# A change to a kernel

A Trainium2 kernel in Tile. Each change is traced through the code before it is run; then its result is given, and at the end why.

## The inputs

From the reference program:

~~~python
D_MODEL = 1024
BATCH = 1
SEQ = 256
DEPTH = 1
N_BRANCH = 4
BRANCH_WIDTH = 512
RWKV_HEADS = 8
RWKV_HEAD_DIM = BRANCH_WIDTH // RWKV_HEADS
RWKV_DECAY_RANK = 64
RWKV_ICL_RANK = 64
RWKV_VALUE_RANK = 32
RWKV_GATE_RANK = 128
RWKV_LNX_EPS = 64e-5
HGRN_HEADS = 4
HGRN_HEAD_DIM = BRANCH_WIDTH // HGRN_HEADS
MLSTM_HEADS = 4
MLSTM_HEAD_DIM = BRANCH_WIDTH // MLSTM_HEADS
CHUNK = 64
LRU_BLOCKS = 8
LRU_BLOCK_DIM = BRANCH_WIDTH // LRU_BLOCKS
LRU_C = 8.0
CONV_WIDTH = 4
N_EXPERTS = 32
TOP_K = 4
D_EXPERT = 1024
SWIGLU_LIMIT = 7.0
SWIGLU_ALPHA = 1.702
EXPERT_BLOCK = 128
D_PLE = 256
LN_EPS = 1e-5
NORM_EPS = 1e-6
DEEPNORM_ALPHA = (2 * DEPTH) ** 0.25
DEEPNORM_BETA = (8 * DEPTH) ** -0.25
RWKV_SPLITS = (BRANCH_WIDTH, BRANCH_WIDTH, BRANCH_WIDTH, RWKV_DECAY_RANK, RWKV_ICL_RANK, RWKV_GATE_RANK)
RWKV_COLS = 3 * BRANCH_WIDTH + RWKV_DECAY_RANK + RWKV_ICL_RANK + RWKV_GATE_RANK
HGRN_COLS = 4 * BRANCH_WIDTH
MLSTM_COLS = 4 * BRANCH_WIDTH + 2 * MLSTM_HEADS
~~~

The reference program's inputs, by name, type and shape:

~~~text
x: float32 [1, 256, 1024]
p: float32 [1, 1, 256, 256]
w_in_first: float32 [1024, 11016]
w_in_rest: float32 [0, 1024, 11048]
rwkv_mu: float32 [1, 1792]
rwkv_w0: float32 [1, 512]
rwkv_w2: float32 [1, 64, 512]
rwkv_a0: float32 [1, 512]
rwkv_a2: float32 [1, 64, 512]
rwkv_v0: float32 [0, 512]
rwkv_v2: float32 [0, 32, 512]
rwkv_g2: float32 [1, 128, 512]
rwkv_k_k: float32 [1, 512]
rwkv_k_a: float32 [1, 512]
rwkv_r_k: float32 [1, 8, 64]
rwkv_lnx_g: float32 [1, 512]
rwkv_lnx_b: float32 [1, 512]
hgrn_lower_bounds: float32 [1, 512]
hgrn_norm_w: float32 [1, 512]
mlstm_conv_w: float32 [1, 4, 1024]
mlstm_conv_b: float32 [1, 1024]
mlstm_i_bias: float32 [1, 4]
mlstm_f_bias: float32 [1, 4]
mlstm_norm_w: float32 [1, 512]
lru_conv_w: float32 [1, 4, 512]
lru_conv_b: float32 [1, 512]
lru_wx: float32 [1, 8, 64, 64]
lru_bx: float32 [1, 8, 64]
lru_wa: float32 [1, 8, 64, 64]
lru_ba: float32 [1, 8, 64]
lru_lambda: float32 [1, 512]
w_branch: float32 [1, 4, 512, 1024]
w_out: float32 [1, 1024, 1024]
ln1_g: float32 [1, 1024]
ln1_b: float32 [1, 1024]
router_w: float32 [1, 1024, 32]
router_b: float32 [1, 32]
expert_w_gu: float32 [1, 32, 1024, 2048]
expert_b_gu: float32 [1, 32, 2048]
expert_w_down: float32 [1, 32, 1024, 1024]
expert_b_down: float32 [1, 32, 1024]
ple_gate_w: float32 [1, 1024, 1024]
ple_proj_w: float32 [1, 256, 1024]
ln2_g: float32 [1, 1024]
ln2_b: float32 [1, 1024]
~~~

## The kernel

This version passes the check below. Parts that the changes do not touch are left out, as marked.

~~~python
import math
from contextlib import ExitStack
import numpy as np
import concourse.bass as bass
import concourse.tile as tile
from concourse import mybir
from concourse._compat import with_exitstack
F32 = mybir.dt.float32
F32R = mybir.dt.float32r
I32 = mybir.dt.int32
U32 = mybir.dt.uint32
AF = mybir.ActivationFunctionType
ALU = mybir.AluOpType
AX = mybir.AxisListType
PSUM = bass.MemoryType.PSUM
D = 1024
T = 256
W = 512
NE = 32
KT = D // 128
ALPHA = 2.0 ** 0.25
KAPPA = math.exp(-0.5)
CAP = 64
# ... lines 24 to 29 left out
    def cols(name, o, n=512):
        return [(name + str(i), [(o + 256 * i, 256)], (0, KT)) for i in range(n // 256)]
    def rows(name, o):
        return [(name + str(i), [(o, 512)], (4 * i, 4 * i + 4)) for i in range(2)]
# ... lines 34 to 41 left out
BLOCKS = _blocks()
BLK = {}
# ... lines 44 to 47 left out
WTOT = _o
PCN = [("mu", 14), ("w0", 4), ("a0", 4), ("kk", 4), ("ka", 4), ("rk", 4), ("hlb", 4), ("mcw", 32), ("mcb", 8),
       ("lcw", 16), ("lcb", 4), ("lbx", 4), ("lba", 4), ("lam", 4), ("ib", 1), ("fb", 1), ("l1g", 8), ("l1b", 8), ("rb", 1), ("hnw", 4), ("mnw", 4),
       ("lnxg", 4), ("lnxb", 4)]
PC = {}
# ... lines 53 to 56 left out
NPC = _o
RW = {}
# ... lines 59 to 62 left out
NRW = _o
CN = {}
# ... lines 65 to 69 left out
NCN = _o
KEPT = CN["bones"][0]
LEVELS = (0, 1, 2, 4, 8, 16, 32)
def _constants():
    c = np.zeros((128, NCN), np.float32)
    p = np.arange(128)
    def put(name, v):
        o, n = CN[name]
        c[:, o:o + n] = np.asarray(v, np.float32).reshape(128, n)
# ... lines 79 to 95 left out
    s, t = p[:, None] % 64, np.arange(64)[None, :]
    for i, b in enumerate(LEVELS):
        lv[:, i] = (s // b % 2 == 0) & (t // b == s // b + 1) if b else s == t
    return c, lv.reshape(128, -1)
AGE = 13
class Arena:
    G, B = 32, 2048 // 32
    def __init__(self, t, cols):
        self.t, self.n = t, cols // self.G
        self.used = np.zeros(self.n, bool)
        self.freed = np.zeros(self.n, np.int64)
        self.now, self.live, self.peak, self.tight, self.low = 1, {}, 0, False, False
    def get(self, shape, dt=F32):
        n = int(np.prod(shape[1:]))
        g = -(-n // self.G)
        if g > self.n:
            return None
        w = np.lib.stride_tricks.sliding_window_view(np.where(self.used, 1 << 60, self.freed), g).max(axis=1)
        if not self.tight:
            edge = np.flatnonzero(np.diff(np.concatenate([[True], self.used, [True]]).astype(int)))
            for a, b in edge.reshape(-1, 2):
                w[a:max(a, b - g + 1)] = [(b - a - g if v < self.now - AGE else v + (1 << 30)) for v in w[a:max(a, b - g + 1)]]
        if self.tight:
            B = self.B
            if g >= B:
                w = np.where(np.arange(len(w)) % B, 1 << 60, w)
            else:
                whole = np.repeat(~self.used[:self.n // B * B].reshape(-1, B).any(axis=1), B)
                whole = np.append(whole, np.zeros(self.n - len(whole), bool))
                w = w + np.where(np.lib.stride_tricks.sliding_window_view(whole, g).any(axis=1), 1 << 40, 0)
        if self.low:
            w = np.where(w < 1 << 60, w >> 40 << 40, w) + np.arange(len(w))
        o = int(np.argmin(w))
        if w[o] >= 1 << 60:
            return None
        self.used[o:o + g] = True
        self.peak = max(self.peak, int(self.used.sum()))
        ap = self.t[:shape[0], o * self.G:o * self.G + n]
        if dt != F32:
            ap = ap.bitcast(dt)
        if len(shape) > 2:
            d = " ".join("abcdef"[:len(shape) - 1])
            ap = ap.rearrange("p (%s) -> p %s" % (d, d), **dict(zip("abcdef", shape[1:])))
        self.live[id(ap)] = (o, g, shape, ap)
        return ap
    def blocks(self):
        return int((~self.used[:self.n // self.B * self.B].reshape(-1, self.B).any(axis=1)).sum())
    def free(self, *aps):
        for ap in aps:
            o, g, _, _ = self.live.pop(id(ap))
            self.used[o:o + g] = False
            self.freed[o:o + g] = self.now
            self.now += 1
class Slots:
    def __init__(self, pool, n):
        self.pool, self.idle, self.live = pool, list(range(n)), {}
    def get(self, dt):
        assert self.idle, "no slot"
        i = self.idle.pop(0)
        t = self.pool.tile([128, 2048], dt, name="slot%d" % i, tag="slot%d" % i)
        self.live[id(t)] = i, t
        return t
    def free(self, t):
        self.idle.append(self.live.pop(id(t))[0])
NSLOT = 14
LAG = 1
BY_POOL = ("v2", "hf0", "lx1", "lx3", "lg0", "lg1", "lg2", "lg3", "g1_0", "g1_2")
KEEP = (2, 2, 1)
PLE = (4, 5)
TOGETHER = 3
COLS = 52736 - NSLOT * 2048 - 1024 - 320 - 256
@with_exitstack
def hybrid_kernel(ctx: ExitStack, tc: tile.TileContext, xT, x, w_in, pc_d, rows_d, cn_d, lv_d, wa2, g2, lrub, w_br,
                  w_out, rw_d, w_gu, b_gu, w_dn, b_dn, pT, w_pg, w_pp, out, dbg=None):
    nc = tc.nc
    V, G, S, PE, SY = nc.vector, nc.gpsimd, nc.scalar, nc.tensor, nc.sync
    pool = ctx.enter_context(tc.tile_pool(name="sb", bufs=1))
    ar = Arena(pool.tile([128, COLS], F32, name="arena"), COLS)
    sl = Slots(ctx.enter_context(tc.tile_pool(name="sl", bufs=1)), NSLOT)
    more = []
    late, clock = [], [0]
    def al(shape, dt=F32):
        while True:
            for a in [ar] + [a for a, _ in more]:
                ap = a.get(shape, dt)
                if ap is not None:
                    return ap
            if not late:
                break
            release(late.pop(0)[1])
        t = sl.get(F32)
        more.append((Arena(t, 2048), t))
        return more[-1][0].get(shape, dt)
    def release(ap):
        if id(ap) in ar.live:
            ar.free(ap)
            return
        a, t = next(m for m in more if id(ap) in m[0].live)
        a.free(ap)
        if not a.live:
            more.remove((a, t))
            sl.free(t)
    def fr(*aps):
        for ap in aps:
            release(ap)
    def fr_later(*aps):
        late.extend((clock[0] + LAG, ap) for ap in aps)
    def tick():
        clock[0] += 1
        while late and late[0][0] <= clock[0]:
            release(late.pop(0)[1])
    ohp = ctx.enter_context(tc.tile_pool(name="ohp", bufs=2))
    dram = ctx.enter_context(tc.tile_pool(name="dram", bufs=1, space=bass.MemoryType.DRAM))
    psp = ctx.enter_context(tc.tile_pool(name="ps", bufs=1, space=PSUM))
    ctx.enter_context(tc.manual_schedule())
    banks, bank_of = list(range(8)), {}
    def bank():
        assert banks, "no bank"
        i = banks.pop(0)
        t = psp.tile([128, 512], F32, name="bank%d" % i, tag="bank%d" % i)
        bank_of[id(t)] = i, t
        return t
    def done_with(*ts):
        for t in ts:
            banks.append(bank_of.pop(id(t))[0])
    def flat(a):
        n = len(a.shape) - 1
        return a if n == 1 else a.rearrange({2: "p a b -> p (a b)", 3: "p a b c -> p (a b c)",
                                             4: "p a b c d -> p (a b c d)"}[n])
    def fetch(src, shape, dt=F32):
        t = al(shape, dt)
        SY.dma_start(flat(t) if len(src.shape) == 2 else t, src)
        return t
    def in_slot(t, shape):
        n = int(np.prod(shape[1:]))
        a = t[:, 0:n]
        return a if len(shape) == 2 else a.rearrange("p (a b) -> p a b", a=shape[1])
    xin = al([128, KT, T])
    xh_t, xl_t = sl.get(F32R), sl.get(F32R)
    xh, xl = in_slot(xh_t, [128, KT, T]), in_slot(xl_t, [128, KT, T])
    stream, place, ready = [], {}, {}
    st = {"next": 0, "out": 0, "ahead": 4, "slots": 1, "keep": 3}
    LATE = "br2_3"
    tails = [("dn", e, 512, 1) for e in (NE - 2, NE - 1)]
    def want(key, src, shape):
        stream.append((key, src, shape))
    def pump():
        while st["next"] < len(stream):
            key, src, shape = stream[st["next"]]
            if st["out"] >= st["ahead"]:
                break
            if key in tails:
                if len(sl.idle) < len(tails):
                    break
                for key, _, shape in stream[st["next"]:]:
                    t = sl.get(F32)
                    place[key] = (sl.free, t)
                    ready[key] = in_slot(t, shape)
                for cc, k, n in ((0, 0, 4), (256, 0, 2), (256, 2, 2)):
                    for key, src, _ in stream[st["next"]:]:
                        src = src.rearrange("p (k c) -> p k c", k=4)
                        SY.dma_start(ready[key][:, k:k + n, cc:cc + 256], src[:, k:k + n, cc:cc + 256])
                st["next"] = len(stream)
                break
            spare = ar.blocks() if ar.tight else 0
            if st["slots"] == 0 and spare + len(sl.idle) <= st["keep"]:
                break
            if len(sl.idle) > st["slots"]:
                t = sl.get(F32)
                place[key] = (sl.free, t)
# ... lines 266 to 289 left out
    def drop(key):
        f, t = place.pop(key)
        f(t)
        del ready[key]
        st["out"] -= 1
    def split(src, lo_eng=None):
        n = int(np.prod(src.shape[1:]))
        t = sl.get(F32R)
        hi, lo = t[:, 0:n], t[:, n:2 * n]
        if len(src.shape) == 3:
            hi, lo = (a.rearrange("p (a b) -> p a b", a=src.shape[1]) for a in (hi, lo))
        S.copy(hi, src)
        (lo_eng or V).tensor_sub(lo, src, hi)
        return t, hi, lo
    def mm3(o, a, b, first, last):
        PE.matmul(o, a[0], b[0], start=first, stop=False)
        PE.matmul(o, a[0], b[1], start=False, stop=False)
        PE.matmul(o, a[1], b[0], start=False, stop=last)
    units, posted = [], set()
    def unit(key, pre, mm, post, name=None, need=None):
        units.append((key, pre, mm, post, name, need))
    def want_block(n):
        o, c, k = BLK[n]
        want(n, w_in[:, o:o + k * c], [128, k, c])
# ... lines 314 to 335 left out
        def mm():
            t, hi, lo = v["w"]
            z = v["z"] = mate["z"] if half else bank()
            if mate is not None:
                mate["z"] = z
            o = z[:m, T * (half or 0):T * (half or 0) + T]
            for k in range(KT):
                mm3(o, (hi[:, k], lo[:, k]), (xh[:, k], xl[:, k]), k == 0, k == KT - 1)
            sl.free(t)
        def post():
            if half == 0:
                return
            z = v["z"]
            use(z if half else z[:m, :T])
            done_with(z)
        unit(key, pre, mm, post, name)
    def z_units(name, n, use):
        for c in range(n):
            key = name + str(c // 2)
            if c % 2 == 0:
                want_block(key)
            z_unit(key, (c % 2) * 128, 128, c % 2 == 1, lambda z, c=c: use(c, z), name + str(c))
# ... lines 358 to 363 left out
                def pre(k0=k0, key=key):
                    v["w", key, k0] = split(ready[key][:, k0:k0 + 2])
                    if k0:
                        drop(key)
                def mm(i=i, k0=k0, key=key):
                    t_, hi, lo = v.pop(("w", key, k0))
                    if i == 0 and k0 == 0:
                        v["z"] = [bank(), bank()]
                    for k in range(2):
                        kk = 4 * i + k0 + k
                        for t in range(2):
                            tt = slice(t * 128, t * 128 + 128)
                            mm3(v["z"][t], (xh[:, kk, tt], xl[:, kk, tt]), (hi[:, k], lo[:, k]), kk == 0, kk == KT - 1)
                    sl.free(t_)
                def post(i=i, k0=k0):
                    if i and k0:
                        for t in range(2):
                            use(t, v["z"][t])
                        done_with(*v["z"])
                unit(key, pre, mm, post, name if i and k0 else None)
    lz = {}
    def C(name):
        o, n = CN[name]
        return lz["cn"][:, o:o + n] if o < KEPT else lz["cn2"][:, o - KEPT:o - KEPT + n]
    def pcs(name, n):
        return lz["pc"][:, PC[name]:PC[name] + n]
    def P(name, i):
        return lz["pc"][:, PC[name] + i:PC[name] + i + 1]
    def col3(a, w):
        return a.rearrange("p (c o) -> p c o", o=1).to_broadcast([128, a.shape[1], w])
    def PB(name, n=4, w=256):
        return col3(pcs(name, n), w)
    def b4():
        return al([128, 4, 256])
    def hb(a, w=128):
        return col3(a, w)
    def hv(a, w=128):
        return a.rearrange("p (h v) -> p h v", v=w)
    def until(*names):
        while any(n not in posted for n in names):
            yield
    yhl = {}
    def new_y(n):
        t = sl.get(F32R)
        return t, in_slot(t, [128, 4, T]), t[:, 1024:2048].rearrange("p (c t) -> p c t", c=4)
# ... lines 409 to 427 left out
    def dump(name, ys):
        if dbg is not None and name in dbg:
            for t in range(2):
                SY.dma_start(dbg[name][t * 128:t * 128 + 128], ys[t])
    def rsqrt(a):
        G.tensor_tensor(a, a, lz["half"].to_broadcast(list(a.shape)), op=ALU.pow)
# ... lines 434 to 445 left out
        V.tensor_reduce(va, hv(y2, width), axis=AX.X, op=ALU.add)
# ... lines 447 to 452 left out
    Z = {}
    def dest(name):
        if name not in Z:
            Z[name] = b4()
        return Z[name]
    def shifted(z, i, o):
        m = P("mu", i)
        S.activation(o, z, AF.Copy, scale=Z["omu"][:, i:i + 1])
        V.scalar_tensor_tensor(o[:, 1:], z[:, :T - 1], m, o[:, 1:], op0=ALU.mult, op1=ALU.add)
    def use_xw(c, z):
        if c == 0:
            Z["omu"] = al([128, 14])
            V.tensor_scalar(Z["omu"], pcs("mu", 14), -1.0, 1.0, op0=ALU.mult, op1=ALU.add)
        Z["xw" + str(c)] = al([128, T])
        shifted(z, 12 + c, Z["xw" + str(c)])
# ... lines 468 to 471 left out
    def rwkv():
# ... lines 473 to 503 left out
        S.activation(eL, Lp, AF.Exp, scale=-KAPPA)
        yield
        S.activation(emL, Lp, AF.Exp, scale=KAPPA)
        S.activation(eLx, Lx, AF.Exp, scale=-KAPPA)
# ... lines 508 to 529 left out
        BK = in_slot(BK_t, [128, 4, 512]).rearrange("p c (n i s) -> p c n i s", n=4, i=2)
        AR_t = sl.get(F32)
        AR = in_slot(AR_t, [128, 4, 512]).rearrange("p c (n i s) -> p c n i s", n=4, i=2)
        def ch(t):
            return t.rearrange("p c (n s) -> p (c n) s", s=64)
        def pick(t, i):
            return t.rearrange("p c n i s -> p (c n) i s")[:, :, i, :]
# ... lines 537 to 556 left out
        MA, MR = [[al([128, 2, 4, 64]) for c in range(4)] for i in range(2)]
        rmask = C("rmask").rearrange("p (o s) -> p o s", o=1).to_broadcast([128, 4, 128])
        hn = [m.rearrange("p h n s -> p (h n) s") for m in MA]
        nbd = dram.tile([2, 32, 32, 32], F32, name="nbd")
# ... lines 561 to 563 left out
        def nb_out(c):
            for d in range(2):
                SY.dma_start(nbd[d, 8 * c:8 * c + 8].rearrange("b s t -> s b t"),
                             hn[c][32 * d:32 * d + 32, :, 32 * d:32 * d + 32])
# ... lines 568 to 584 left out
        NB = al([128, 32, 32])
# ... lines 586 to 603 left out
        VS = []
# ... lines 605 to 630 left out
        XT = al([128, 16, 32])
        G.tensor_copy(XT, X.rearrange("p i k -> p k i"))
        fr_later(NB, X, prd)
        for _ in tm:
# ... lines 635 to 637 left out
        YT = al([64, 32, 64])
        XQ = al([64, 32, 32])
        X11, Q = XQ[0:32], XQ[32:64]
        G.memset(YT[32:64, :, 0:32], 0.0)
        xtd = dram.tile([2, 32, 16, 2, 32], F32, name="xtd")
# ... lines 643 to 649 left out
        def heads(a, j):
            return a.rearrange("p (c j v) -> p c j v", c=4, j=2)[:, :, j]
        def pairs(p, j):
            return p[64 * j:64 * j + 64, 0:256].rearrange("p (c v) -> p c v", c=4)
        def akv_of(n):
            p = bank()
            for h in range(8):
                PE.matmul(pairs(p, h % 2)[:, h // 2], MA[h // 2][64:128, h % 2, n], VS[n][64:128, h * 64:h * 64 + 64],
                          start=True, stop=True)
            for j in range(2):
                S.copy(heads(VS[n][0:64], j), pairs(p, j))
            done_with(p)
# ... lines 662 to 688 left out
        def finish(t, y, r0):
            V.tensor_add(y, y, r0)
            fr(r0)
            yield from head_norm(y, 64e-5, 64, True)
            yA.append(y)
# ... lines 694 to 770 left out
        for _ in fin:
# ... lines 772 to 780 left out
    def use_tok(name, func):
        def use(t, z):
            if t == 0:
                Z[name] = al([128, 2, 512])
            S.activation(Z[name][:, t], z, func)
        return use
    z_tok("hi", use_tok("hi", AF.Copy))
    z_tok("hg", use_tok("hg", AF.Copy))
    def hgrn():
# ... lines 790 to 802 left out
        S.activation(ta, ta, AF.Exp, scale=-1.0)
        S.activation(tb, zf, AF.Exp, scale=-1.0)
        yield
        G.tensor_scalar_min(tb, tb, 1e18)
        S.activation(ta, ta, AF.Ln, bias=1.0)
        V.scalar_tensor_tensor(hP, zf, 0.0, ta, op0=ALU.min, op1=ALU.subtract)
# ... lines 809 to 812 left out
        S.activation(hk, zf, AF.Sigmoid, scale=-1.0)
# ... lines 814 to 826 left out
        def prods(b, k, q):
            p = bank()
            for t in range(2):
                for h in range(4):
                    o = slice((t * 4 + h) * 64, (t * 4 + h) * 64 + 64)
                    for g in range(2):
                        gg = slice(t * 128 + g * 64, t * 128 + g * 64 + 64)
                        PE.matmul(p[64 * g:64 * g + 64, o], k[:, h, gg], q[:, h, gg], start=True, stop=True)
            i = LEVELS.index(b)
            V.copy_predicated(near, lz["lv"][:, i:i + 1, :].to_broadcast([128, 8, 64]), hv(p, 64))
            done_with(p)
# ... lines 838 to 841 left out
            def two(a, i):
                return a.rearrange("p h (n two b) -> p (h n) two b", two=2, b=b)[:, :, i, :]
# ... lines 844 to 905 left out
        yield from to_channels(1, yB, "hnw")
    def conv(z, acc, w, nt, c, bias):
        S.activation(acc, z, AF.Identity, scale=P(w, 3 * nt + c), bias=P(bias, c))
        for j in range(3):
            d = 3 - j
            V.scalar_tensor_tensor(acc[:, d:], z[:, :T - d], P(w, j * nt + c), acc[:, d:], op0=ALU.mult, op1=ALU.add)
    def use_mif(z):
        i4 = Z["mif"] = al([36, T])
        S.activation(i4[0:4], z[0:4], AF.Identity, bias=lz["pc"][0:4, PC["ib"]:PC["ib"] + 1])
        S.activation(i4[32:36], z[32:36], AF.Identity, bias=lz["pc"][32:36, PC["fb"]:PC["fb"] + 1])
# ... lines 916 to 919 left out
    def use_mv(t, z):
        if t == 0:
            Z["mv"] = al([128, 2, 4, 129])
            G.memset(Z["mv"][:, :, :, 128:129], 1.0)
        S.copy(Z["mv"][:, t, :, 0:128], hv(z))
    z_tok("mv", use_mv)
    z_tok("mo", use_tok("mo", AF.Sigmoid))
    def mlstm():
# ... lines 928 to 983 left out
        SC = 128.0 ** -0.5
# ... lines 985 to 997 left out
        V.scalar_tensor_tensor(W1, hv(p), SC, W1, op0=ALU.mult, op1=ALU.mult)
# ... lines 999 to 1038 left out
        S.activation(lt[0], lt[0], AF.Exp, scale=-1.0)
# ... lines 1040 to 1088 left out
        S.activation(u1, u1, AF.Sqrt, scale=2.0)
# ... lines 1090 to 1111 left out
    ORD = (1, 2, 3, 0)
    sgs, M = {}, {}
    def gate_units(n, cs=range(8)):
        mate = {}
        for c in cs:
            key = "g%d%d" % (n, c // 2)
            if c % 2 == 0:
                want_block(key)
            def use(z, c=c):
                sg = sgs[n, c // 2] = al([128, 2, T])
                S.activation(sg, z.rearrange("p (a t) -> p a t", a=2), AF.Sigmoid)
            z_unit(key, (c % 2) * 128, 128, c % 2 == 1, use, "g%d_%d" % (n, c), half=c % 2, mate=mate)
# ... lines 1124 to 1130 left out
            def pre(d2=d2, key=key, v=v):
                v["w"] = split(ready[key][:, d2 % 2])
                if d2 % 2:
                    drop(key)
            def mm(d2=d2, v=v):
                t, hi, lo = v["w"]
                _, yh, yl = yhl[n]
                p = v["p"] = bank()
                for j in range(2):
                    for c in range(4):
                        o = slice((j * 4 + c) * 128, (j * 4 + c) * 128 + 128)
                        mm3(p[:, j * T:j * T + T], (hi[:, o], lo[:, o]), (yh[:, c], yl[:, c]), c == 0, c == 3)
                sl.free(t)
# ... lines 1144 to 1169 left out
    PARTS = [(0, 0, 512), (0, 512, 512), (1, 0, 512), (1, 512, 256), (1, 768, 256)]
    def out_units():
        v = {}
        def pre(d):
            v[d] = split(ready["wo%d" % (d // 2)][:, d % 2])
            if d % 2:
                drop("wo%d" % (d // 2))
        def mm(ds, parts, last):
            for t, o, n in parts:
                tt = slice(t * 128, t * 128 + 128)
                for d in ds:
                    _, hi, lo = v[d]
                    mh, ml = in_slot(M["h"], [128, 8, T])[:, d], in_slot(M["l"], [128, 8, T])[:, d]
                    if d == 0:
                        acc[t, o] = bank()
                    mm3(acc[t, o][:, 0:n], (mh[:, tt], ml[:, tt]), (hi[:, o:o + n], lo[:, o:o + n]), d == 0, d == 7)
            if last:
                for d in ds:
                    sl.free(v.pop(d)[0])
        def nothing():
            pass
# ... lines 1191 to 1207 left out
    def want_up(i):
        for half in ((0, 0), (1, 0), (0, 1), (1, 1)):
            c0 = half[0] * D + half[1] * 512
            for k in range(2):
                for e in (2 * i, 2 * i + 1):
                    want(("gu", e, c0, k), w_gu[e, c0 // 512, k], [128, 4, 512])
    def want_down(i):
        for j in range(2):
            for k in range(2):
                for e in (2 * i, 2 * i + 1):
                    want(("dn", e, j * 512, k), w_dn[e, j, k], [128, 4, 512])
        if i in PLE:
            j = PLE.index(i)
            for k in range(2):
                want(("pg", 0, j * 512, k), w_pg[j, k], [128, 4, 512])
            want(("pp", 0, j * 512, 0), w_pp[j], [128, 2, 512])
# ... lines 1224 to 1227 left out
    want_down(NE // 2 - 1)
    st["ahead"] = 2
    pump()
    lz["pc"] = fetch(pc_d, [128, NPC])
    lz["half"] = al([128, 1])
    G.memset(lz["half"], -0.5)
    lz["wa2"] = fetch(wa2, [128, W])
    st["ahead"] = 3
    pump()
    lz["cn"] = fetch(cn_d[:, 0:KEPT], [128, KEPT])
# ... lines 1238 to 1241 left out
    def step():
        for g in list(chains):
            if next(g, "end") == "end":
                chains.remove(g)
    L = len(units)
    for u in range(-2, L + 1):
        tick()
        pump()
        if u + 2 < L:
            units[u + 2][1]()
        if 0 <= u < L:
            need = units[u][5]
            while need is not None and not need():
                step()
            units[u][2]()
        if u >= 1:
            units[u - 1][3]()
            if units[u - 1][4]:
                posted.add(units[u - 1][4])
            if units[u - 1][4] == LATE:
                ar.tight = ar.low = True
                st["ahead"], st["slots"] = 1 << 30, 4
                lz["x1"] = [fetch(x[t * 128:t * 128 + 128], [128, D]) for t in range(2)]
                lz["rsup"] = ohp.tile([128, 256], F32R, name="rsup", bufs=1)
                S.copy(lz["rsup"][:, 0:128], C("sup"))
                S.copy(lz["rsup"][:, 128:256], C("ones"))
                lz["rw"] = fetch(rw_d, [128, KT, NE])
                ar.low = False
            if units[u - 1][4] == "br0_3":
                lz["bias_t"], lz["bias"] = sl.get(F32R), []
                for i, a in enumerate(lz["raw"]):
                    b = lz["bias_t"][0:a.shape[0], i * D:i * D + D]
                    S.copy(b, a)
                    for q in range(NE, a.shape[0], 2 * NE):
                        G.tensor_sub(b[q:q + NE], a[q:q + NE], b[q:q + NE])
                    lz["bias"].append(b)
                fr_later(*lz.pop("raw"))
            if units[u - 1][4] == "g0_7":
                sl.free(xh_t)
                sl.free(xl_t)
                fr(lz["cn2"], Z["omu"])
                ar.low = True
                lz["raw"] = [al([128, D]), al([2 * NE, D])]
                for j, src in enumerate((b_gu[:, 0:D], b_gu[:, D:2 * D], b_dn)):
                    for i in range(2):
                        q = (2 * (j % 2) + i) * NE
                        SY.dma_start(lz["raw"][j // 2][q:q + NE], src)
                lz["pT"] = fetch(pT, [128, 2, T])
                ar.low = False
                st["ahead"], st["slots"] = 1 << 30, 4
        if u >= 0:
            step()
        if u + 2 == L:
            st["slots"] = 2
    assert not chains
    sl.free(M["h"])
    sl.free(M["l"])
    x1, ms = lz["x1"], [al([128, 3]) for t in range(2)]
    s6 = [al([128, 4, 6]) for t in range(2)]
    pump()
    tp = [bank() for k2 in range(3)]
    def summed(t, o, n):
        V.scalar_tensor_tensor(x1[t][:, o:o + n], x1[t][:, o:o + n], ALPHA, acc[t, o][:, 0:n], op0=ALU.mult, op1=ALU.add)
        for i in range(o // 256, (o + n) // 256):
            V.bn_stats(s6[t][:, i], x1[t][:, i * 256:i * 256 + 256])
        done_with(acc[t, o])
    def normed(t):
        m = ms[t]
        V.bn_aggr(m[:, 0:2], s6[t])
        V.tensor_scalar_add(m[:, 2:3], m[:, 1:2], 1e-5)
        rsqrt(m[:, 2:3])
        for j in range(2):
            a = x1[t][:, j * 512:j * 512 + 512]
            V.tensor_scalar(a, a, m[:, 0:1], m[:, 2:3], op0=ALU.subtract, op1=ALU.mult)
    def turned(t):
        for k2 in range(4):
            for j in range(2):
                o = (2 * k2 + j) * 128
                PE.transpose(tp[k2][:, j * T + t * 128:j * T + t * 128 + 128], x1[t][:, o:o + 128], C("ident"))
    summed(*PARTS[0])
    summed(*PARTS[1])
    normed(0)
    summed(*PARTS[2])
    summed(*PARTS[3])
    tp.append(bank())
    turned(0)
    summed(*PARTS[4])
    normed(1)
    turned(1)
    x1s = [split(a, G) for a in x1]
    fr(*ms, *s6)
    def gained(o, p, k2):
        for j in range(2):
            k = 2 * k2 + j
            if j:
                S.activation(o[:, k], p[:, j * T:j * T + T], AF.Identity, scale=P("l1g", k), bias=P("l1b", k))
            else:
                V.tensor_scalar(o[:, k], p[:, j * T:j * T + T], P("l1g", k), P("l1b", k), op0=ALU.mult, op1=ALU.add)
    moe = x1
    def residual(t):
        for j in range(2):
            p = bank()
            for k in range(4):
                PE.transpose(p[:, k * 128:k * 128 + 128], xT1[:, 4 * j + k, t * 128:t * 128 + 128], C("ident"))
            S.activation(moe[t][:, j * 512:j * 512 + 512], p, AF.Copy, scale=ALPHA)
            done_with(p)
    xT1, lgT = al([128, KT, T]), al([128, T])
    pl = bank()
    for k2 in range(4):
        gained(xT1, tp[k2], k2)
        done_with(tp[k2])
    for k in range(KT):
        o = k % 4 * NE
        PE.matmul(pl[o:o + NE, 0:T], lz["rw"][:, k], xT1[:, k], start=k < 4, stop=k >= 4, tile_position=(0, o))
    S.activation(lgT, pl[:, 0:T], AF.Identity, bias=P("rb", 0))
    done_with(pl)
    residual(0)
    pl = bank()
    for t in range(2):
        PE.matmul(pl[:, t * NE:t * NE + NE], lgT[:, t * 128:t * 128 + 128], C("sel3"), start=True, stop=True)
    residual(1)
    st["slots"] = 0
    ses, narrow, wide = {}, {}, {}
    def select(i):
        ses[i] = ohp.tile([128, 2 * CAP], F32R, name="se")
        G.tensor_copy(ses[i].rearrange("p (e s) -> p e s", e=2), col3(C("sel3")[:, 2 * i:2 * i + 2], CAP))
    bias, early = lz["bias"], []
    def add_bias(p, se, j, o):
        bs, n = slice(2 * NE * (j % 2), 2 * NE * (j % 2) + 2 * NE), p.shape[1]
        PE.matmul(p, se[bs], bias[j // 2][bs, o:o + n], start=True, stop=False)
    def biased(p, se, c0, j):
        if p in early:
            early.remove(p)
            return
        add_bias(p, se, j, c0 % D)
    iota = C("iota")
    def over(a, n):
        return a.rearrange("p t (o j) -> p t o j", o=1).to_broadcast([128, 2, n, a.shape[2]])
    pg0 = [bank(), bank()]
    m8, i8, f8 = al([128, 2, 8]), al([128, 2, 8], U32), al([128, 2, 8])
    e4, sm = al([128, 2, 4]), al([128, 2, 1])
    oh4, gw, rk = al([128, 2, NE, 4]), al([128, 2, NE]), al([128, 2, NE])
    mk = ohp.tile([128, 2, NE], F32R, name="mk", bufs=1)
    for t in range(2):
        lt = pl[:, t * NE:t * NE + NE]
        V.max(m8[:, t], lt)
        V.max_index(i8[:, t], m8[:, t], lt)
    done_with(pl)
    select(0)
    biased(pg0[0], ses[0], 0, 0)
    V.tensor_copy(f8, i8)
    V.tensor_tensor(oh4, iota[:, 0:NE].rearrange("p (t e o) -> p t e o", t=1, o=1).to_broadcast([128, 2, NE, 4]),
                    over(f8[:, :, 0:4], NE), op=ALU.is_equal)
    with nc.allow_low_precision(reason="every sum is 0 or 1"):
        V.tensor_reduce(mk, oh4, axis=AX.X, op=ALU.add)
# ... lines 1397 to 1407 left out
    def weigh():
        V.tensor_reduce(sm, e4, axis=AX.X, op=ALU.add)
        V.reciprocal(sm, sm)
        V.tensor_mul(e4, e4, sm.to_broadcast([128, 2, 4]))
        V.tensor_mul(oh4, oh4, over(e4, NE))
        V.tensor_reduce(gw, oh4, axis=AX.X, op=ALU.add)
        fr(m8, i8, f8, e4, sm, oh4)
    def gather(q):
        oh = ohp.tile([128, 2, 4, CAP], F32R, name="oh")
        io = iota[:, 1:1 + CAP].rearrange("p (o s) -> p o s", o=1).to_broadcast([128, 4, CAP])
        for t in range(2):
            V.tensor_tensor(oh[:, t], io, col3(rk[:, t, 4 * q:4 * q + 4], CAP), op=ALU.is_equal)
        if q == 0:
            biased(pg0[1], ses[0], D, 1)
            early.extend(pg0)
        xg = al([128, KT, 4 * CAP])
        for k2 in range(KT // 2):
            p = bank()
            for j in range(2):
                k = 2 * k2 + j
                for t in range(2):
                    for i in range(2):
                        PE.matmul(p[:, j * 256:j * 256 + 256], x1s[t][1 + i][:, k * 128:k * 128 + 128], flat(oh[:, t]),
                                  start=t == 0 and i == 0, stop=t == 1 and i == 1)
            gained(xg, p, k2)
            done_with(p)
            if k2 == 1:
                xg_of[q] = xg, None
                yield
                if q == 0:
                    weigh()
                pg, pgT = al([128, 2, 4, CAP]), al([128, 2, 2, 128])
                xg_of[q] = xg, pgT
                for t in range(2):
                    V.tensor_mul(pg[:, t], oh[:, t], col3(gw[:, t, 4 * q:4 * q + 4], CAP))
        p = bank()
        for e2 in range(2):
            for t in range(2):
                PE.transpose(p[:, (e2 * 2 + t) * 128:(e2 * 2 + t) * 128 + 128], flat(pg[:, t, 2 * e2:2 * e2 + 2]),
                             C("ident"))
        S.copy(pgT, p.rearrange("p (a b c) -> p a b c", a=2, b=2))
        done_with(p)
        fr(pg)
        yield
    def chunk(*key):
        pump()
        return ready[key]
    def swiglu(g_, u_, s_, pg):
        V.tensor_scalar_min(g_, pg[0], 7.0)
        S.activation(s_, g_, AF.Sigmoid, scale=1.702)
        V.tensor_scalar(u_, pg[1], -7.0, 7.0, op0=ALU.max, op1=ALU.min)
        V.tensor_mul(g_, g_, s_)
        V.scalar_tensor_tensor(u_, u_, 1.0, g_, op0=ALU.add, op1=ALU.mult)
    def prod(p, se, ex, lhs, kind, c0, b0, ks):
        if ks[0] == 0:
            biased(p, se, c0, b0)
        for k in ks:
            for a in range(2):
                PE.matmul(p[64 * a:64 * a + 64], lhs(a, k), chunk(kind, ex[a], c0, k // 4)[:, k % 4], start=False,
                          stop=k == KT - 1)
            if k % 4 == 3:
                for a in range(2):
                    drop((kind, ex[a], c0, k // 4))
                    pump()
    def combine(pgT, half, y, o):
        n = y.shape[1]
        for t in range(2):
            p = bank()
            PE.matmul(p[:, 0:n], pgT[:, half, t], y, start=True, stop=True)
            V.tensor_add(moe[t][:, o:o + n], moe[t][:, o:o + n], p[:, 0:n])
            done_with(p)
        fr(y)
        if half and o + n == D:
            fr(pgT)
    def stats2(o, n):
        for i in range(o // 256, (o + n) // 256):
            for t in range(2):
                V.bn_stats(s2[t][:, i], moe[t][:, i * 256:i * 256 + 256])
    def ending(ex, lhs, se, pgT):
        ps, ys = [bank(), bank()], []
        part = [slice(h * 256, h * 256 + 256) for h in range(2)]
        def down(h, k, s):
            for a in range(2):
                PE.matmul(ps[h][64 * a:64 * a + 64, 0:256], lhs(a, k), ready["dn", ex[a], 512, s][:, k % 4, part[h]],
                          start=False, stop=k == KT - 1)
        for h in range(2):
            add_bias(ps[h][:, 0:256], se, 2, 512 + h * 256)
            for k in LO:
                down(h, k, 0)
        combine(*rest.pop())
        stats2(0, 512)
        for h in range(2):
            for k in HI:
                down(h, k, 1)
                if h and k == 5:
                    combine(pgT, 1, ys[0], 512)
                    stats2(512, 256)
            ys.append(al([128, 256]))
            S.copy(ys[h], ps[h][:, 0:256])
        combine(pgT, 1, ys[1], 768)
        stats2(768, 256)
        done_with(*ps)
    LO, HI, ALL = range(0, 4), range(4, 8), range(0, 8)
    rest = []
    act, hTs = {}, {}
    def turn(i, j):
        if j == 0:
            hTs[i] = al([128, KT, 2 * CAP])
        u = act.pop((i, j))
        p = bank()
        for f in range(4):
            PE.transpose(p[:, f * 128:f * 128 + 128], u[:, f * 128:f * 128 + 128], C("ident"))
        S.copy(hTs[i][:, 4 * j:4 * j + 4], p.rearrange("p (f s) -> p f s", f=4))
        done_with(p)
        fr(u)
    def up(i):
        ex = (2 * i, 2 * i + 1)
        xg = xg_of[i // 2][0]
        xs = [xg[:, :, (e % 4) * CAP:(e % 4) * CAP + CAP] for e in ex]
        if i + 1 < NE // 2:
            select(i + 1)
        se = ses[i]
        def lx(a, k):
            return xs[a][:, k]
        for j in range(2):
            pg = [bank(), bank()] if i or j else pg0
            prod(pg[0], se, ex, lx, "gu", j * 512, 0, LO)
            if i == 0 and j == 0:
                next(first)
            if i and j == 0:
                turn(i - 1, 0)
                turn(i - 1, 1)
            prod(pg[0], se, ex, lx, "gu", j * 512, 0, HI)
            if j == 0:
                for a in rest:
                    combine(*a)
                del rest[:]
            if i == 0:
                st["keep"] = KEEP[j]
            prod(pg[1], se, ex, lx, "gu", D + j * 512, 1, ALL)
            g_, u_, s_ = al([128, 512]), al([128, 512]), al([128, 512])
            swiglu(g_, u_, s_, pg)
            done_with(*pg)
            fr(g_, s_)
            act[i, j] = u_
        if i == 0:
            st["keep"] = 5
    def down(i, filler):
        ex, se = (2 * i, 2 * i + 1), ses.pop(i)
        hT = hTs.pop(i)
        def lh(a, k):
            return hT[:, k, a * CAP:a * CAP + CAP]
        last = i == NE // 2 - 1
        p = bank()
        prod(p, se, ex, lh, "dn", 0, 2, LO)
        filler()
        prod(p, se, ex, lh, "dn", 0, 2, HI)
        for j in range(2):
            if j:
                if last:
                    ending(ex, lh, se, xg_of[i // 2][1])
                    break
                p = bank()
                prod(p, se, ex, lh, "dn", 512, 2, LO)
                prod(p, se, ex, lh, "dn", 512, 2, HI)
            y = al([128, 512])
            S.copy(y, p)
            done_with(p)
            rest.append((xg_of[i // 2][1], i % 2, y, j * 512))
        fr(hT)
    def ple(j):
        cc = slice(j * 512, j * 512 + 512)
        pp = [bank(), bank()]
        for k in range(KT):
            for t in range(2):
                PE.matmul(pp[t], xT1[:, k, t * 128:t * 128 + 128], chunk("pg", 0, j * 512, k // 4)[:, k % 4],
                          start=k == 0, stop=k == KT - 1)
            if k % 4 == 3:
                drop(("pg", 0, j * 512, k // 4))
                pump()
        for t in range(2):
            sg = al([128, 512])
            S.activation(sg, pp[t], AF.Sigmoid)
            p = bank()
            for k in range(2):
                PE.matmul(p, lz["pT"][:, k, t * 128:t * 128 + 128], chunk("pp", 0, j * 512, 0)[:, k], start=k == 0,
                          stop=k == 1)
            V.tensor_mul(sg, sg, p)
            V.tensor_add(moe[t][:, cc], moe[t][:, cc], sg)
            fr(sg)
            done_with(p)
        done_with(*pp)
        drop(("pp", 0, j * 512, 0))
        pump()
    OB = 96
    ob = []
    def some():
        ob.append(ob.pop(0))
        return ob[-1]
    def overflow(e, ec, blk_no):
        s0 = 1 + CAP + blk_no * OB
        em = al([128, NE])
        V.tensor_scalar(em, iota[:, 0:NE], ec, None, op0=ALU.is_equal)
        se = ov["se"]
        tmp = al([128, NE])
        col = al([128, 4])
        V.tensor_mul(tmp, C("sel3"), em)
        V.tensor_reduce(col[:, 0:1], tmp, axis=AX.X, op=ALU.add)
        V.tensor_copy(se[:, 0:OB], col[:, 0:1].to_broadcast([128, OB]))
        oh = ov["oh"]
        pg = al([128, 2, 4 * CAP])
        for t in range(2):
            V.tensor_mul(tmp, rk[:, t], em)
# ... lines 1621 to 1624 left out
            V.tensor_scalar_mul(pg[:, t, 0:OB], oh[:, t, 0:OB], col[:, 1:2])
        xg = al([128, KT, 4 * CAP])
        for k in range(KT):
            p = some()
            for t in range(2):
                for i in range(2):
                    PE.matmul(p[:, 0:OB], x1s[t][1 + i][:, k * 128:k * 128 + 128], oh[:, t, 0:OB],
                              start=t == 0 and i == 0, stop=t == 1 and i == 1)
            S.activation(xg[:, k, 0:OB], p[:, 0:OB], AF.Identity, scale=P("l1g", k), bias=P("l1b", k))
        pgT = al([128, 2, 2, 128])
        p = some()
        for t in range(2):
            PE.transpose(p[0:OB, t * 128:t * 128 + 128], pg[:, t, 0:OB], C("ident"))
        S.copy(pgT[0:OB, 0], p[0:OB, 0:256].rearrange("p (b c) -> p b c", b=2))
        hT = al([128, KT, 2 * CAP])
        def dyn(w, c):
            ts = [al([128, 4, 512]) for i in range(2)]
            for i in range(2):
                SY.dma_start(flat(ts[i]), w[bass.ds(e, 1), c, i].rearrange("o p c -> p (o c)"))
            return ts
        for j in range(2):
            pq = []
            for half in range(2):
                p = some()
                add_bias(p[0:OB], se[:, 0:OB], half, j * 512)
                w = dyn(w_gu, 2 * half + j)
                for k in range(KT):
                    PE.matmul(p[0:OB], xg[:, k, 0:OB], w[k // 4][:, k % 4], start=False, stop=k == KT - 1)
                fr(*w)
                pq.append(p[0:OB])
            ga_, up_ = al([128, 512]), al([128, 512])
            sg_ = al([128, 512])
            swiglu(ga_[0:OB], up_[0:OB], sg_[0:OB], pq)
            p = some()
            for f in range(4):
                PE.transpose(p[:, f * 128:f * 128 + OB], up_[0:OB, f * 128:f * 128 + 128], C("ident")[0:OB, 0:OB])
            S.copy(hT[:, 4 * j:4 * j + 4, 0:OB], p.rearrange("p (f s) -> p f s", f=4)[:, :, 0:OB])
            fr(ga_, up_, sg_)
        y = al([128, D])
        for j in range(2):
            cc = slice(j * 512, j * 512 + 512)
            p = some()
            add_bias(p[0:OB], se[:, 0:OB], 2, j * 512)
            w = dyn(w_dn, j)
            for k in range(KT):
                PE.matmul(p[0:OB], hT[:, k, 0:OB], w[k // 4][:, k % 4], start=False, stop=k == KT - 1)
            fr(*w)
            S.copy(y[0:OB, cc], p[0:OB])
            for t in range(2):
                p = some()
                PE.matmul(p, pgT[0:OB, 0, t], y[0:OB, cc], start=True, stop=True)
                V.tensor_add(moe[t][:, cc], moe[t][:, cc], p)
        fr(em, tmp, col, pg, xg, pgT, hT, y)
    ov = {}
    def overflows():
        ov["se"] = ohp.tile([128, 2 * CAP], F32R, name="se")
        ov["oh"] = ohp.tile([128, 2, 4 * CAP], F32R, name="oh")
        ob.extend(bank() for i in range(6))
        ec = al([128, 1])
        with tc.If(lz["most"] > CAP):
            G.memset(ec, 0.0)
            with tc.For_i(0, NE) as e:
                for blk_no in range(2):
                    overflow(e, ec, blk_no)
                V.tensor_scalar_add(ec, ec, 1.0)
        fr(ec)
        done_with(*ob)
    first = gather(0)
    next(first)
    st["keep"] = 0
    pump()
    st["keep"] = KEEP[2]
    fr(lz["rw"], lgT)
    s2, m2 = [al([128, 4, 6]) for t in range(2)], [al([128, 4]) for t in range(2)]
    def filler(i):
        if i == NE // 2 - 1:
            for a in rest:
                combine(*a)
            del rest[:]
        if i == NE // 2 - 2:
            turn(i + 1, 0)
            turn(i + 1, 1)
        if i == NE // 2 - 3:
            for name in ("ln2g", "ln2b"):
                wide[name] = al([128, D])
                for j in range(2):
                    cc = slice(j * 512, j * 512 + 512)
                    p = bank()
                    PE.matmul(p, narrow["one"], narrow[name][:, cc], start=True, stop=True)
                    S.copy(wide[name][:, cc], p)
                    done_with(p)
            fr(*narrow.values())
        if i % 2 == 0:
            q = i // 2
            fr(xg_of[q][0])
            if q + 1 < NE // 4:
                for _ in gather(q + 1):
                    pass
    up(0)
    for i in range(NE // 2):
        if i == 0:
            p = bank()
            for t in range(2):
                PE.matmul(p[0:1, 0:NE], lz["rsup"][:, 128:129], mk[:, t], start=t == 0, stop=t == 1)
            cmx, cmi = al([1, 1]), al([1, 1], I32)
            V.tensor_reduce(cmx, p[0:1, 0:NE], axis=AX.X, op=ALU.max)
            V.tensor_copy(cmi, cmx)
            done_with(p)
        if i == 1:
            lz["most"] = nc.values_load(cmi[0:1, 0:1], min_val=0, max_val=T)
            fr(cmx, cmi)
        if i == NE // 2 - 4:
            for name in ("ln2g", "ln2b"):
                o, n = RW[name]
                narrow[name] = al([1, n])
                SY.dma_start(narrow[name], rows_d[:, o:o + n])
            narrow["one"] = al([1, 128])
            G.memset(narrow["one"], 1.0)
        if i + 1 < NE // 2:
            up(i + 1)
        else:
            overflows()
        down(i, lambda: filler(i))
        if i in PLE:
            ple(PLE.index(i))
        if i == PLE[1]:
            fr(xT1, lz["pT"])
    for t in range(2):
        m = m2[t]
        V.bn_aggr(m[:, 0:2], s2[t])
        V.tensor_scalar_add(m[:, 2:3], m[:, 1:2], 1e-5)
        rsqrt(m[:, 2:3])
    m = m2[0]
    V.scalar_tensor_tensor(m[:, 3:4], m[:, 0:1], -1.0, m[:, 2:3], op0=ALU.mult, op1=ALU.mult)
    for t, j in ((0, 1), (0, 0), (1, 0), (1, 1)):
        m, cc = m2[t], slice(j * 512, j * 512 + 512)
        o = moe[t][:, cc]
        if (t, j) == (0, 1):
            S.activation(o, o, AF.Identity, scale=m[:, 2:3], bias=m[:, 3:4])
            G.tensor_mul(o, o, wide["ln2g"][:, cc])
            G.tensor_add(o, o, wide["ln2b"][:, cc])
        else:
            V.scalar_tensor_tensor(o, o, m[:, 0:1], wide["ln2g"][:, cc], op0=ALU.subtract, op1=ALU.mult)
            V.scalar_tensor_tensor(o, o, m[:, 2:3], wide["ln2b"][:, cc], op0=ALU.mult, op1=ALU.add)
        (S if (t, j) == (0, 1) else SY).dma_start(out[t * 128:t * 128 + 128, cc], o)
def _layout(i):
# ... lines 1771 to 1773 left out
    for _, segs, (k0, k1) in BLOCKS:
        cols = [w[k0:k1, :, o:o + n] if o is not None else np.zeros((k1 - k0, 128, n), w.dtype) for o, n in segs]
        blk = np.concatenate(cols, axis=2)
        parts.append(blk.transpose(1, 0, 2).reshape(128, -1))
    w_in = np.concatenate(parts, axis=1)
    def ch(a):
        return a.reshape(-1, 128).T
    def col4(a, q=0):
        o = np.zeros((128, 1), a.dtype)
        o[q:q + 4, 0] = a.reshape(-1)
        return o
    def col(a):
        return np.concatenate([a.reshape(-1, 1), np.zeros((128 - a.size, 1), a.dtype)])
# ... lines 1787 to 1793 left out
    bd = np.zeros((128, 2, 4, 128), i["lru_wx"].dtype)
    for a, n in enumerate(("lru_wx", "lru_wa")):
        for g in range(8):
            o = 64 * (g % 2)
# ... lines 1798 to 1800 left out
    def chunks(a):
        e, r, c = a.shape
        return f(a.reshape(e, r // 512, 4, 128, c // 512, 512).transpose(0, 4, 1, 3, 2, 5)).reshape(
            e, c // 512, r // 512, 128, 2048)
# ... lines 1805 to 1813 left out
_INS = ["xT", "x", "w_in", "pc_d", "rows_d", "cn_d", "lv_d", "wa2", "g2", "lrub", "w_br", "w_out", "rw_d", "w_gu",
        "b_gu", "w_dn", "b_dn", "pT", "w_pg", "w_pp"]
def kernel(**inputs):
# ... lines 1817 to 1821 left out
    for name in _INS:
        a = np.ascontiguousarray(laid[name])
        arrays["in_" + name] = a
        args.append(nc.dram_tensor("in_" + name, a.shape, mybir.dt.from_np(a.dtype), kind="ExternalInput").ap())
    out = nc.dram_tensor("out_0", (T, D), F32, kind="ExternalOutput").ap()
    with tile.TileContext(nc) as tc:
        hybrid_kernel(tc, *args, out)
    r = run_bass_kernel_spmd(nc, [arrays], core_ids=[0])
    return np.asarray(r.results[0]["out_0"]).reshape(1, T, D)
~~~

## The check

Each version is built for the chip and then run in the instruction-level simulator with its race detector on. The run must end, and the outputs must be finite and agree with the reference within bounds. A version can fail by a data race, a semaphore race, a deadlock, NaN or inf, wrong values, a read of memory that it has not written, or a refusal by the build. The simulator fills memory that was never written with NaN and refuses most reads of bytes that still belong to an earlier tile. Tile gives a tile its slot at its first write; tiles of one tag take their slots in the order in which the code first writes them, while other ready work may be reordered; a deadlock over slots is found when the kernel is built.

## Change 1, to the kernel above

~~~diff
--- before.py
+++ after.py
@@ -1267,15 +1267,6 @@
                 S.copy(lz["rsup"][:, 128:256], C("ones"))
                 lz["rw"] = fetch(rw_d, [128, KT, NE])
                 ar.low = False
-            if units[u - 1][4] == "br0_3":
-                lz["bias_t"], lz["bias"] = sl.get(F32R), []
-                for i, a in enumerate(lz["raw"]):
-                    b = lz["bias_t"][0:a.shape[0], i * D:i * D + D]
-                    S.copy(b, a)
-                    for q in range(NE, a.shape[0], 2 * NE):
-                        G.tensor_sub(b[q:q + NE], a[q:q + NE], b[q:q + NE])
-                    lz["bias"].append(b)
-                fr_later(*lz.pop("raw"))
             if units[u - 1][4] == "g0_7":
                 sl.free(xh_t)
                 sl.free(xl_t)
@@ -1291,6 +1282,15 @@
                 st["ahead"], st["slots"] = 1 << 30, 4
         if u >= 0:
             step()
+        if u + 6 == L:
+            lz["bias_t"], lz["bias"] = sl.get(F32R), []
+            for i, a in enumerate(lz["raw"]):
+                b = lz["bias_t"][0:a.shape[0], i * D:i * D + D]
+                S.copy(b, a)
+                for q in range(NE, a.shape[0], 2 * NE):
+                    V.tensor_sub(b[q:q + NE], a[q:q + NE], b[q:q + NE])
+                lz["bias"].append(b)
+            fr(*lz.pop("raw"))
         if u + 2 == L:
             st["slots"] = 2
     assert not chains
@@ -1328,7 +1328,11 @@
     summed(*PARTS[4])
     normed(1)
     turned(1)
-    x1s = [split(a, G) for a in x1]
+    x1s = []
+    for a in x1:
+        t = sl.get(F32R)
+        x1s.append((t, t[:, 0:D], t[:, D:2 * D]))
+        S.copy(x1s[-1][1], a)
     fr(*ms, *s6)
     def gained(o, p, k2):
         for j in range(2):
@@ -1350,6 +1354,8 @@
     for k2 in range(4):
         gained(xT1, tp[k2], k2)
         done_with(tp[k2])
+    for a, (_, hi, lo) in zip(x1, x1s):
+        V.tensor_sub(lo, a, hi)
     for k in range(KT):
         o = k % 4 * NE
         PE.matmul(pl[o:o + NE, 0:T], lz["rw"][:, k], xT1[:, k], start=k < 4, stop=k >= 4, tile_position=(0, o))
@@ -1569,6 +1575,8 @@
                     break
                 p = bank()
                 prod(p, se, ex, lh, "dn", 512, 2, LO)
+                if i == NE // 2 - 2:
+                    combine(*rest.pop())
                 prod(p, se, ex, lh, "dn", 512, 2, HI)
             y = al([128, 512])
             S.copy(y, p)
@@ -1742,8 +1750,11 @@
             G.memset(narrow["one"], 1.0)
         if i + 1 < NE // 2:
             up(i + 1)
-        else:
+        if i == NE // 2 - 5:
+            st["keep"] = 9
+        if i == NE // 2 - 3:
             overflows()
+            st["keep"] = 5
         down(i, lambda: filler(i))
         if i in PLE:
             ple(PLE.index(i))
~~~

### Trace

**1. The hunks.**
- Loop over units: the `br0_3` block is removed. It built `lz["bias_t"]` (one F32R slot) and `lz["bias"]`, and freed `raw` late.
- The same block is added at `u + 6 == L`, with the subtraction on `V` and a plain `fr`.
- `x1s`: `split(a, G)` becomes a slot plus `S.copy` for the high half. The low half comes from `V.tensor_sub(lo, a, hi)` after the `gained` loop.
- `down`: at `i == 14`, `combine(*rest.pop())` is added between the LO and HI products of j=1 (one bank, `moe`, `pgT`).
- Main loop: `keep` is 9 from i=11. `overflows()` moves from i=15 to i=13, between `up(14)` and `down(13)`. This touches tags `se` and `oh` of `ohp` (bufs=2), six banks, `rk`, `moe` and arena space. `keep` returns to 5.

**2. Bias block.** Is `raw` written before the new place? `raw` is allocated and loaded when `g0_7` posts. `units` is partly built in omitted lines, so the distance from `g0_7` to `L-6` cannot be counted here. `ORD = (1, 2, 3, 0)` puts branch 0 last, with its `br0` units and then the out units behind it, which is consistent with `raw` being present. The first reader of `lz["bias"]` is `bias, early = lz["bias"], []`, after the loop, so the name exists by then.

For operands, `V.tensor_sub(b[q:q+NE], a[q:q+NE], b[q:q+NE])` has both SBUF inputs starting at the same partition q, either 32 or 96, hence in the same quadrant. The Trainium skill's VectorE page ties its hang to two SBUF inputs in different quadrants, which does not apply. `fr` without delay only makes arena bytes reusable. Any later writer of that range in the one `arena` tile is ordered by tracked accesses. No fault is shown.

**3. The split of x1.** `x1s[i]` remains `(t, hi, lo)`, each part D=1024 columns, so `x1s[t][1 + i]` still selects hi and lo. Could `a` change before the late subtraction? `moe = x1`, and `residual(0)` writes `moe[0]`. That call stands after the router matmuls, so it follows the new `V.tensor_sub`. `gather(0)` reads `lo` later still. Both inputs start at partition 0. This place closes on program order plus tracked dependencies.

**4. The extra combine.** What is in `rest` at i=14, j=1?
- `up(15)` runs first, and at j=0 it combines everything and executes `del rest[:]`.
- `down(14)` j=0 then appends one entry: half 0, offset 0.
- `filler(14)` touches no `rest`.
- The pop therefore takes exactly that entry, and `fr(y)` happens once.
- `if half and o + n == D` is false, so `pgT` survives.
- The j=1 entry is appended afterwards and is consumed by `filler(15)`.
- In `down(15)`, j=0 appends one entry and `ending` pops it.

Banks: p is held and `combine` takes one, out of eight. The counts agree.

**5. Banks and trace-time space at the new place.** After `up(14)`, both `pg` pairs are returned by `done_with(*pg)` and `turn` has returned its bank. Eight are idle, so six for `ob` can be taken, and `done_with(*ob)` returns them before `down(13)` calls `bank()`.

Space inside one `overflow`: `xg` takes 2048 columns, two weight buffers 4096, `pg`+`pgT`+`hT` 2048, plus three small tiles. That is roughly four blocks of 2048 columns. Later `y` and the three swiglu buffers come when the weights are free. `st["keep"] = 9` stops ordinary prefetch at nine spare blocks from i=11 on. The exact live set depends on omitted lines of `pump`, so no total can be formed. The reserve exceeds the demand, and nothing printed shows "no slot".

**6. Tag `oh` at the new place.** The `oh` tiles are used only inside `gather`. The last call before i=13 is `gather(7)`, from `filler(12)`, and the `for _ in gather(q + 1)` loop finishes it there. Its `oh` readers all precede the If. `ov["oh"]` can therefore have a slot.

**7. Tag `se` at the new place.** The pool is `tc.tile_pool(name="ohp", bufs=2)`. `select(i)` and `overflows` both create `name="se"` of the same shape, without `bufs=1`, so the two slots are shared. Sequence by hand:
- First trips: `select(0)`, then `up(0)` writes ses[1]. `up(1)` asks for ses[2] while `down(0)` still has to read ses[0]. The copy for ses[2] can be deferred until `down(0)` has finished, since its first reader is `up(2)`, which is later. This stands in straight-line code, where ready work of other engines may pass it.
- Middle, i=7: `up(8)` asks for ses[9], which takes the slot of ses[7] after `down(7)`. Same shape.
- i=12: `up(13)` asks for ses[14], which takes the slot of ses[12] after `down(12)`. That ends before iteration 13.
- i=13: `up(14)` runs `select(15)`. ses[13] and ses[14] hold both slots, so ses[15] needs ses[13] released. The last read of ses[13] is in `down(13)`, through `se = ses.pop(i)` and `add_bias`.

The old position was i=15. There `down(13)` and `down(14)` had already been written, no further `select` existed, and only ses[15] was live. `ov["se"]` took the slot of ses[14].

**8. Can the waiting writes step around the If?** `overflows()` now stands between `up(14)` and `down(13)`, and contains `with tc.If(lz["most"] > CAP)` around a `For_i`. An If is scheduled as one discrete unit, and its contents do not interleave with outside instructions. `V.tensor_copy(se[:, 0:OB], ...)`, the first write of `ov["se"]`, is inside it.

Tiles of one tag are first written in code order, so ses[15] must have its slot before `ov["se"]`. ses[15] waits for `down(13)`, whose matmuls stand after the If.

Even with ses[15] left aside, ses[13] and ses[14] both have readers only after the If (`down(13)`, `down(14)`), so there is no slot for `ov["se"]`. Could `down(13)` be hoisted above the If as a whole? `ses[14]` is also needed by `down(14)`, which depends on `turn(14, ...)`, and those calls sit in later fillers. A third slot would also require `ov["se"]` to follow `down(14)`. Moving two whole iterations over a control-flow block is not something the scheduler does here, because `tc.manual_schedule()` keeps each engine's instructions, and the If among them, in the written order. The slot request closes into a cycle: the If needs a slot, the slot needs the readers, and the readers come after the If.

**9. Does the data decide it?** The cycle is over slot assignment when the program is built. It holds whether or not `most` exceeds CAP at run time.

**10. Weighing.** The bias, x1 and combine edits close. The distance to `L-6` and the live space stay partly unseen, but both look provided for. The moved `overflows()` asks for a third and a fourth `se` tile while two with later readers fill a two-slot tag, across an If boundary. That is expected on every schedule, so the forecast is a slot deadlock reported while the kernel is built.

Verdict before the run: it deadlocks (chance of passing: 5 in 100).

### Result

The version deadlocked.

~~~text
DeadlockException: Deadlock detected!
Tile se_7504 (needed by I-7505, InstTensorCopy from kernel.py::1373) is waiting for a slot of tag 'se' (without tag= or offset=, a tile's tag is its name) of pool 'ohp' (bufs=2); all of that tag's slots are held by se_7069, se_7257.
If the tiles on a line above must be live at the same time, raise bufs= for their tag or give some of them another tag.
  line 1838, in kernel: with tile.TileContext(nc) as tc:
~~~

## Trying a fix

Steps 7 and 8 found this. se_7504, written by select's copy (line 1373), is ses[15]; se_7069 and se_7257 are ses[13] and ses[14], read after the moved If. The If must precede up(14), and ov["se"] needs storage outside the tag: rsup, last read at i=0 in printed lines.

~~~diff
--- before.py
+++ after.py
@@ -1686,5 +1686,5 @@
     ov = {}
     def overflows():
-        ov["se"] = ohp.tile([128, 2 * CAP], F32R, name="se")
+        ov["se"] = lz["rsup"]
         ov["oh"] = ohp.tile([128, 2, 4 * CAP], F32R, name="oh")
         ob.extend(bank() for i in range(6))
@@ -1749,11 +1749,11 @@
             narrow["one"] = al([1, 128])
             G.memset(narrow["one"], 1.0)
+        if i == NE // 2 - 3:
+            overflows()
+            st["keep"] = 5
         if i + 1 < NE // 2:
             up(i + 1)
         if i == NE // 2 - 5:
             st["keep"] = 9
-        if i == NE // 2 - 3:
-            overflows()
-            st["keep"] = 5
         down(i, lambda: filler(i))
         if i in PLE:
~~~

Before the If only ses[13] and ses[14] hold slots, and the If asks for none; ses[15] comes after it and waits for down(13) in straight-line code. All eight banks are idle after down(12). No storage is added. Likely risks are a later rsup reader in left-out lines, or arena placement that starves pump, since overflow now allocates before up(14). Both look small beside the closed cycle. Chance of passing: 82 in 100.

The patched version passed the check.

The run confirms that the cycle is gone; the patched version was not run on a chip. The patch cures the fault, and gives up having `up(14)` ahead of the If. "The If must precede up(14)" and "needs storage outside the tag" are too strong: by the slot count, four `se` slots would serve the If behind `up(14)`. Whether the run entered the If is not shown, so the reuse of `rsup`, which leans on left-out lines, is not proven.

## Why change 1 failed

The rule comes from the message: a tile waits while every slot of its tag is held, and `se` in `ohp` has `bufs=2`. An If is one discrete unit and, inside a `tc.manual_schedule()` over all engines as here, keeps its written place, so a write ahead of it cannot wait for readers behind it. In the passing kernel the If stood at i=15, after `down(13)` and `down(14)`, so the same `bufs=2` sufficed and ready work could release the slot.

On a chip. The build stops while the instructions are being ordered, so no program exists and nothing reaches a chip.

The trace in hindsight. The forecast was right. Step 7 decided it by counting `ses[13]`, `ses[14]` and `ses[15]` against two slots, and step 8 added the If.

False details:
- Step 5, `y` among the buffers that "come when the weights are free": `y` is taken between weight loads, but it stays live beside both `dyn(w_dn, j)` loads. With `xg`, the weights, `pg`, `pgT` and `hT` that is 9,216 columns, four and a half blocks, before the small tiles.
- Step 8, on the `turn(14, ...)` calls, "those calls sit in later fillers": they are in `up(15)`; `filler(14)` turns 15.
- Step 8, "`ses[13]` and `ses[14]` both have readers only after the If": the `biased` matmuls of `up(13)` and `up(14)` read them before it; only their last readers, in `down(13)` and `down(14)`, stand after it.
- Step 8, "A third slot would also require `ov["se"]` to follow `down(14)`": with three slots it would need only the slot of `ses[13]`, after `down(13)`; with two slots it needs that of `ses[14]`, after `down(14)`.
- Step 10, the moved `overflows()` "asks for a third and a fourth `se` tile": it asks for one, `ov["se"]`, the fourth. The third comes from `select(15)`, and the message names that `select` copy.

Steps 2 and 5 leaned on left-out lines (the place of `L-6`, the live space). The patched version keeps the bias block, the late subtraction, the extra `combine` and `overflows()` at i=13, now ahead of `up(14)`, so those doubts close for that version as far as the check goes.

To carry over. When an If or loop block is placed or moved, list for each rotating tag the tiles first written before the block whose last readers stand after it. Add at least the most tiles of that tag that must be live at once inside it, and compare the count with `bufs`.
